# A change to a kernel

A Trainium2 kernel in Tile. Each change is traced through the code before it is run; then its result is given, and at the end why.

## The inputs

From the reference program:

~~~python
D_MODEL = 1024
BATCH = 1
SEQ = 1024
DEPTH = 1
N_MEM = 256
D_MIX = D_MODEL
D_A = D_MIX // 4
D_B = D_MIX // 4
D_C = D_MIX // 2
H_A = 4
H_B = 4
H_C = 4
DH_A = D_A // H_A
DH_B = D_B // H_B
DH_C = D_C // H_C
CHUNK = 128
CONV_B = 31
CONV_C = 4
CONV_F = 3
N_XHEADS = 4
DH_X = D_MODEL // N_XHEADS
D_FF = ((8 * D_MODEL // 3 + 255) // 256) * 256
D_IN = 2 * D_A + 2 * D_B + 2 * D_C + 2 * H_C
RMS_EPS = 1e-6
LN_EPS = 1e-5
kernel_name = "hybrid_gmlp_conformer_mlstm_trunk"
_drawn_inputs = setup_inputs
def setup_inputs(seed: int = 0) -> dict:
    key = jax.random.key(seed)
    ks = iter(jax.random.split(key, 48))
    def nrm(shape, scale):
        return jax.random.normal(next(ks), shape, jnp.float32) * scale
    L = DEPTH
    return {
        "x": nrm((BATCH, SEQ, D_MODEL), 1.0),
        "mem": nrm((BATCH, N_MEM, D_MODEL), 1.0),
        "norm_mix_g": 1.0 + nrm((L, D_MODEL), 0.02),
        "w_in": nrm((L, D_MODEL, D_IN), D_MODEL ** -0.5),
        "b_igate": nrm((L, H_C), 0.1),
        "b_fgate": jax.random.uniform(next(ks), (L, H_C), jnp.float32, 3.0, 6.0),
        "ln_a_g": 1.0 + nrm((L, D_A), 0.02),
        "ln_a_b": nrm((L, D_A), 0.02),
        "w_s": nrm((L, H_A, CHUNK, CHUNK), CHUNK ** -0.5),
        "b_s": 1.0 + nrm((L, H_A, CHUNK), 0.1),
        "conv_b_w": nrm((L, CONV_B, D_B), CONV_B ** -0.5),
        "conv_b_b": nrm((L, D_B), 0.02),
        "gn_b_g": 1.0 + nrm((L, D_B), 0.02),
        "gn_b_b": nrm((L, D_B), 0.02),
        "conv_c_w": nrm((L, CONV_C, D_C), CONV_C ** -0.5),
        "conv_c_b": nrm((L, D_C), 0.02),
        "w_q_c": nrm((L, H_C, DH_C, DH_C), DH_C ** -0.5),
        "w_k_c": nrm((L, H_C, DH_C, DH_C), DH_C ** -0.5),
        "w_v_c": nrm((L, H_C, DH_C, DH_C), DH_C ** -0.5),
        "hn_c_g": 1.0 + nrm((L, D_C), 0.02),
        "skip_c": 1.0 + nrm((L, D_C), 0.02),
        "w_out": nrm((L, D_MIX, D_MODEL), D_MIX ** -0.5),
        "norm_x_g": 1.0 + nrm((L, D_MODEL), 0.02),
        "norm_mem_g": 1.0 + nrm((L, D_MODEL), 0.02),
        "w_xq": nrm((L, D_MODEL, D_MODEL), D_MODEL ** -0.5),
        "w_xkv": nrm((L, D_MODEL, 2 * D_MODEL), D_MODEL ** -0.5),
        "w_xo": nrm((L, D_MODEL, D_MODEL), D_MODEL ** -0.5),
        "norm_ffn_g": 1.0 + nrm((L, D_MODEL), 0.02),
        "w_up": nrm((L, D_MODEL, 2 * D_FF), D_MODEL ** -0.5),
        "conv_f_w": nrm((L, CONV_F, D_FF), CONV_F ** -0.5),
        "conv_f_b": nrm((L, D_FF), 0.02),
        "w_down": nrm((L, D_FF, D_MODEL), D_FF ** -0.5),
        "final_g": 1.0 + nrm((D_MODEL,), 0.02),
    }
def setup_inputs(seed=0):
    import zlib
    import numpy as np
    out = dict(_drawn_inputs(seed))
    spreads = {}
    factors = {'norm_mix_g': 2.946,
     'b_igate': 192.335,
     'ln_a_g': 8.0,
     'ln_a_b': 8.0,
     'conv_b_b': 5.063,
     'gn_b_g': 8.0,
     'gn_b_b': 8.0,
     'conv_c_b': 4.638,
     'hn_c_g': 8.0,
     'skip_c': 8.0,
     'norm_x_g': 8.0,
     'norm_mem_g': 8.0,
     'norm_ffn_g': 13.346,
     'conv_f_b': 16.62,
     'final_g': 20.624}
    for name, (base, spread) in spreads.items():
        noise = np.random.default_rng([zlib.crc32(name.encode()), seed]).standard_normal(out[name].shape)
        drawn = base * np.exp(spread * noise) if base else spread * noise
        out[name] = __import__('jax').numpy.asarray(drawn.astype(out[name].dtype))
    for name, factor in factors.items():
        out[name] = (out[name] * factor).astype(out[name].dtype)
    return out
~~~

## The kernel

This version passes the check below. Parts that the changes do not touch are left out, as marked.

~~~python
from contextlib import ExitStack
import concourse.bass as bass
from concourse import mybir
from concourse.masks import make_identity
F32 = mybir.dt.float32
F32R = mybir.dt.float32r
AF = mybir.ActivationFunctionType
ALU = mybir.AluOpType
AX = mybir.AxisListType
PSUM = bass.MemoryType.PSUM
P = 128
D = 1024
KT = D // P
S = 1024
TN = 512
WARM = 11
TB = 512
NB = S // TB
NM = 256
NCH = S // P
HC = 4
# ... lines 22 to 27 stand in the diff
OUT_A, OUT_B = 6, 2
T4, T2 = 6, 4
YA, YB, YH = 4, 2, 4
SEQ = [("v",), ("gates",), ("conv", 0), ("conv", 1), ("head", 0), ("head", 1), ("out", 0), ("norm", 0),
       ("head", 2), ("u", 0), ("out", 1), ("out", 2), ("u", 1), ("norm", 1), ("head", 3), ("out", 3)]
TILES = dict(conv=lambda j: [4 + j, 6 + j], v=lambda: [2, 3], head=lambda j: [8 + j], out=lambda j: [12 + j],
             u=lambda j: [j])
XLOAD = [2, 3, 5, 7, 8, 9, 10, 11]
C_MIX, C_X, C_MEM, C_FFN, C_FIN = 0, 8, 16, 24, 32
# ... lines 37 to 39 left out
C_CCW = C_GNB + 2
# ... lines 41 to 43 left out
C_CBB = C_SKIP + 4
C_CFW = C_CBB + 2
C_CFB = C_CFW + 3 * NFF
C_GATE = C_CFB + NFF
C_LNG = C_GATE + 8
C_LNB = C_LNG + 2
C_BS = C_LNB + 2
C_BM = C_BS + 256
C_SG = C_BM + 8
C_SN = C_SG + 2
# ... lines 54 to 61 stand in the diff
        i = len(self.made)
        nc = self.nc
        src = self.srcs[i]
# ... lines 65 to 73 stand in the diff
            lo = self.pool.tile([P, 1088], F32R, tag="wlo", name=f"wlo{i}")
        if len(src.shape) == 3:
            parts = [(slice(0, src.shape[1] * src.shape[2]), src)]
        elif i == 0:
            parts = [(slice(0, 512), src[:, 0:512]), (slice(512, 1024), src[:, 512:1024])]
        else:
            parts = [(slice(0, src.shape[1]), src)]
        for j, (s, part) in enumerate(parts):
            dst = raw[:, s]
            if len(src.shape) == 3:
                dst = dst.rearrange("p (x m) -> p x m", x=src.shape[1])
            nc.sync.dma_start(out=dst, in_=part)
            for f in between[j:j + 1]:
                f()
            eng = nc.vector.tensor_copy if i == 0 else nc.scalar.copy
            eng(out=hi[:, s], in_=raw[:, s])
            nc.vector.tensor_tensor(out=lo[:, s], in0=raw[:, s], in1=hi[:, s].bitcast(F32), op=ALU.subtract)
        self.made.append((hi, lo))
    @staticmethod
    def small(src):
        return len(src.shape) == 3
    def fill(self):
        while len(self.made) < len(self.srcs):
            if sum(not self.small(src) for src in self.srcs[self.at:len(self.made)]) > self.ahead:
                break
            self._issue()
    def next(self):
        self.fill()
        self.at += 1
        return self.made[self.at - 1]
def trunk(ctx, tc, a, outT, outN):
    nc = tc.nc
    mm = nc.tensor.matmul
    V, A, G = nc.vector, nc.scalar, nc.gpsimd
# ... lines 108 to 114 stand in the diff
    def acc_ps(name):
        return pacc.tile([P, TB], F32, tag="acc", name=name)
    def ms_ps(name):
        return pms.tile([P, TB], F32, tag="ms", name=name)
    start = ExitStack()
    sp = start.enter_context(tc.tile_pool(name="start", bufs=1))
    cst = const.tile([P, C_ALL], F32, name="cst")
    nc.sync.dma_start(out=cst[:, 0:C_CBW], in_=a["cst"][:, 0:C_CBW])
# ... lines 123 to 134 stand in the diff
        pair = [2 * hd, 2 * hd + 1]
        ksrc = [kvd[4 * hd:4 * hd + 2].rearrange("x p m -> p x m")] + [a["w_xqT"][i] for i in pair]
        vsrc = [kvd[4 * hd + 2:4 * hd + 4].rearrange("x p m -> p x m")] + [a["w_xo"][i] for i in pair]
        if hd == 0:
            wo = [a["w_out"][n] for n in range(8)]
# ... lines 140 to 152 stand in the diff
    def split(hi, lo, src):
        A.copy(out=hi, in_=src)
        V.tensor_tensor(out=lo, in0=src, in1=hi.bitcast(F32), op=ALU.subtract)
    mhl = (sp.tile([P, KT, NM], F32R, name="mhi"), sp.tile([P, KT, NM], F32R, name="mlo"))
    def split_mem(ks):
        for k in ks:
            splitg(mhl[0][:, k], mhl[1][:, k], memT[:, k], col(C_MEM + k))
    def load_mem(k):
        nc.sync.dma_start(out=memT[:, k:k + 2], in_=msrc[:, k:k + 2])
    st.raws, st.nraw = sp, 4
    ones = const.tile([P, P], F32, name="ones")
    V.memset(ones, 1.0)
    ps = ms_ps("warm")
    for i in range(WARM):
        mm(ps[:, 0:P], lhsT=ones, rhs=ones, start=True, stop=True)
    scr = sp.tile([P, 1], F32, name="scr")
    A.activation(out=scr, in_=ones[:, 0:1], func=AF.Identity)
    split_mem(range(0, 2))
    st._issue([lambda: (load_mem(2), split_mem([2, 3])), lambda: (load_mem(4), split_mem([4, 5]))])
    st._issue()
# ... lines 173 to 175 left out
    ident = const.tile([P, P], F32, name="ident")
    make_identity(nc, ident)
    onesr = const.tile([P, P], F32R, name="onesr")
    V.tensor_copy(out=onesr, in_=ones)
    mhalf = const.tile([P, 32], F32, name="mhalf")
    V.memset(mhalf, -0.5)
    def mm3(ps, w, x, ws, xs, first, last):
        mm(ps, lhsT=ws(w[0]), rhs=xs(x[0]), start=first, stop=False)
        mm(ps, lhsT=ws(w[0]), rhs=xs(x[1]), start=False, stop=False)
        mm(ps, lhsT=ws(w[1]), rhs=xs(x[0]), start=False, stop=last)
    def gemm(ps, w, x, ks=range(KT)):
        ks = list(ks)
        for i, k in enumerate(ks):
            mm3(ps, w, x, lambda t: t[:, k * P:(k + 1) * P], lambda t: t[:, k, :], i == 0, i == len(ks) - 1)
    def rstd(dst, src, mul, eps, n, pool):
        t = pool.tile([P, 32], F32, tag="rstd", name="rstd", bufs=2)
        V.tensor_scalar(out=t[:, :n], in0=src, scalar1=mul, scalar2=eps, op0=ALU.mult, op1=ALU.add)
        G.tensor_tensor(out=dst, in0=t[:, :n], in1=mhalf[:, :n], op=ALU.pow)
    def sumsq(acc, src, first, pool, eng=G):
        if first:
            A.activation(out=acc, in_=src, func=AF.Square)
        else:
            n = acc.shape[-1]
            sq = pool.tile([P, TB], F32, tag="sq", name="sq", bufs=2)
            A.activation(out=sq[:, :n], in_=src, func=AF.Square)
            eng.tensor_tensor(out=acc, in0=acc, in1=sq[:, :n], op=ALU.add)
    def rms_tok(rs, acc, nt, pool):
        ps = ms_ps("ssq")
        for t in range(nt):
            mm(ps[:, t:t + 1], lhsT=acc[:, t * P:(t + 1) * P], rhs=ones[:, 0:1], start=True, stop=True)
        rstd(rs, ps[:, 0:nt], 1.0 / D, EPS_RMS, nt, pool)
    def rms_bc(dst, rs, nt, pool, tag="sq"):
        rh = pool.tile([P, 4], F32R, tag="rh", name="rh")
        rl = pool.tile([P, 4], F32, tag="rl", name="rl")
        V.tensor_copy(out=rh[:, 0:nt], in_=rs)
        V.tensor_tensor(out=rl[:, 0:nt], in0=rs, in1=rh[:, 0:nt].bitcast(F32), op=ALU.subtract)
        ps = ms_ps("rsb")
        for i, r in enumerate((rh.bitcast(F32), rl)):
            dg = pool.tile([P, 4, P], F32R, tag=tag, name="dg", bufs=2 if tag == "sq" else T2)
            for t in range(nt):
                V.tensor_scalar(out=dg[:, t], in0=ident, scalar1=r[:, t:t + 1], scalar2=None, op0=ALU.mult)
            mm(ps[:, :nt * P], lhsT=onesr, rhs=dg[:, 0:nt, :].rearrange("p t c -> p (t c)"), start=i == 0, stop=i == 1)
        if dst is None:
            return ps[:, :nt * P]
        A.copy(out=dst, in_=ps[:, :nt * P])
    x = [big.tile([P, KT, TB], F32, tag="b16", name=f"x{b}") for b in range(NB)]
# ... lines 222 to 228 left out
    rsb = const.tile([P, NB, TB], F32, name="rsb")
    hn = [(big.tile([P, KT, TB], F32R, tag="b16", name=f"h1hi{b}"),
           big.tile([P, KT, TB], F32R, tag="b16", name=f"h1lo{b}")) for b in range(NB)]
    sqx = [sp.tile([P, TB], F32, name=f"sqx{b}") for b in range(NB)]
    wait = []
    for n in range(16):
# ... lines 235 to 242 left out
        ps = acc_ps("kv")
        gemm(ps[:, :NM], w, mhl)
        def put(n=n, ps=ps):
            kv = rsb[:, n // 2 % 2, n % 2 * NM:(n % 2 + 1) * NM]
            V.tensor_tensor(out=kv, in0=ps[:, :NM], in1=rsmb, op=ALU.mult)
            nc.scalar.dma_start(out=kvd[4 * (n % 8 // 2) + 2 * (n // 8) + n % 2], in_=kv)
        wait.append(put)
        if n == 1:
            rms_tok(rsm, sqm, 2, sp)
        if n == 2:
            rms_bc(rsmb, rsm, 2, sp)
        if n > 1:
            for f in wait:
                f()
            wait = []
        if n == 12:
            st.raws, st.nraw = wst, 2
        if n - 2 in XLOAD:
            k = XLOAD.index(n - 2)
            for b in range(NB):
                splitg(hn[b][0][:, k], hn[b][1][:, k], x[b][:, k], col(C_MIX + k))
# ... lines 264 to 279 stand in the diff
    V.tensor_scalar(out=cst[:, HALF0:HALF1], in0=cst[:, HALF0:HALF1], scalar1=0.5, scalar2=None, op0=ALU.mult)
    start.close()
    mix = ExitStack()
    mp = mix.enter_context(tc.tile_pool(name="mix", bufs=2))
    def t4(name, bufs=None):
        return mp.tile([P, 1040], F32, tag="t4", name=name, bufs=T4)
    def t2(name):
        return mp.tile([P, TB], F32, tag="t2", name=name, bufs=T2)
    for h in range(4):
        G.affine_select(out=wsT[:, h], in_=wsT[:, h], pattern=[[1, P]], compare_op=ALU.is_ge, fill=0.0,
                        base=0, channel_multiplier=-1)
    y = [big.tile([P, KT, TB], F32, tag="b16", name=f"y{b}") for b in range(NB)]
    def small(name, n, p=P, bufs=1):
        return mp.tile([p, n], F32, name=name, bufs=bufs)
    emt, atok, wg, dec = small("emt", 32), small("atok", 32), small("wg", 32), small("dec", 32)
    mb = small("mb", 64)
    Mb = mp.tile([64, NCH, P], F32R, name="Mb", bufs=1)
    def blockrows(dst, src):
        n = src.shape[0]
        V.tensor_tensor(out=dst, in0=src[:, None, :].to_broadcast([n, NCH, P]),
# ... lines 300 to 304 left out
        A.activation(out=lab, in_=ftok, func=AF.Abs)
        A.activation(out=lab, in_=lab, func=AF.Exp, scale=-1.0)
        A.activation(out=lab, in_=lab, func=AF.Ln, bias=ones[:, 0:1])
        V.tensor_scalar(out=lmn, in0=ftok, scalar1=0.0, scalar2=None, op0=ALU.min)
        V.tensor_tensor(out=lf, in0=lmn, in1=lab, op=ALU.subtract)
        yield
        ps = ms_ps("grow")
# ... lines 312 to 314 left out
        A.copy(out=grow, in_=ps[0:32, 0:256])
        gx = t2("gx")
        bc, ar, cm, Mr = (gx[0:32, i * P:(i + 1) * P] for i in range(4))
        V.tensor_tensor_scan(out=bc, data0=ones[0:32, :], data1=grow[:, P:], initial=0.0, op0=ALU.mult, op1=ALU.add)
        V.tensor_tensor(out=ar, in0=grow[:, 0:P], in1=bc, op=ALU.subtract)
        V.tensor_tensor_scan(out=cm, data0=ar, data1=ar, initial=-3.0e38, op0=ALU.max, op1=ALU.max)
        yield
        ps = ms_ps("r1")
# ... lines 323 to 325 left out
        A.copy(out=r1, in_=ps[0:1, 0:64])
# ... lines 327 to 332 left out
        V.tensor_copy(out=r2[:, 0:32].rearrange("p (h c) -> p h c", c=8)[:, :, 1:8],
                      in_=mnx.rearrange("p (h c) -> p h c", c=8)[:, :, 0:7])
        V.tensor_tensor(out=r2[:, 32:64], in0=r2[:, 0:32], in1=r1[:, 32:64], op=ALU.max)
        yield
        ps = ms_ps("mb")
        mm(ps[:, 0:64], lhsT=ones[0:1, :], rhs=r2, start=True, stop=True)
        A.copy(out=mb, in_=ps[:, 0:64])
        ps = ms_ps("mc")
        mm(ps[0:32, 0:1], lhsT=r2[:, 0:32], rhs=ones[0:1, 0:1], start=True, stop=True)
        mcol = small("mcol", 1, 32)
        A.copy(out=mcol, in_=ps[0:32, 0:1])
        V.tensor_scalar(out=Mr, in0=cm, scalar1=mcol, scalar2=None, op0=ALU.max)
        V.tensor_tensor(out=bc, in0=bc, in1=Mr, op=ALU.add)
        yield
        ps = ms_ps("tk")
        nc.tensor.transpose(ps[:, 0:32], bc, ident[0:32, 0:32])
        nc.tensor.transpose(ps[:, 32:64], ar, ident[0:32, 0:32])
        A.activation(out=emt, in_=ps[:, 0:32], func=AF.Exp, scale=-1.0)
        A.copy(out=atok, in_=ps[:, 32:64])
        V.tensor_tensor(out=wg, in0=atok, in1=mb[:, 32:64], op=ALU.subtract)
        A.activation(out=wg, in_=wg, func=AF.Exp)
        V.tensor_tensor(out=dec, in0=mb[:, 0:32], in1=mb[:, 32:64], op=ALU.subtract)
        A.activation(out=dec, in_=dec, func=AF.Exp)
        Mh = mp.tile([32, P], F32R, tag="mhgh", name="Mh", bufs=1)
        V.tensor_copy(out=Mh, in_=Mr)
        blockrows(Mb[0:32], Mh.bitcast(F32))
        V.tensor_tensor(out=Mr, in0=Mr, in1=Mh.bitcast(F32), op=ALU.subtract)
# ... lines 360 to 381 left out
        V.tensor_tensor(out=dst, in0=ps, in1=rsb[:, b], op=ALU.mult)
    def silu2(dst, u, th):
        V.scalar_tensor_tensor(out=dst, in0=th, scalar=1.0, in1=u, op0=ALU.add, op1=ALU.mult)
    def head(j):
# ... lines 386 to 396 left out
        for b in range(NB):
            u = y[b][:, 4 + j]
            for k in range(4):
                src, wk = xc[:, b * TB + k:b * TB + k + TB], col(C_CCW + 4 * j + k)
# ... lines 401 to 433 left out
        for b in range(NB):
# ... lines 435 to 437 left out
            wi = t2("wi")
            c0 = 1 if b == 0 else 0
            for c in range(c0, 4):
                r = r0 + 4 * b + c
                A.activation(out=wi[:, c * P:(c + 1) * P], in_=ps[:, c * P:(c + 1) * P], func=AF.Exp,
                             bias=mb[:, r:r + 1])
# ... lines 444 to 449 left out
            for c in range(4):
                r = r0 + 4 * b + c
                A.activation(out=wt[:, c * P:(c + 1) * P], in_=ps[:, c * P:(c + 1) * P], func=AF.Exp,
                             bias=atok[:, r:r + 1])
# ... lines 454 to 464 left out
        for g0, g1 in ((0, 3), (3, 6), (6, 8)):
# ... lines 466 to 489 left out
    def head_out(j, oc, oc_evac, num3, mv):
# ... lines 491 to 494 left out
        V.scalar_tensor_tensor(out=dm, in0=den, scalar=-1.0, in1=den, op0=ALU.mult, op1=ALU.max)
        V.tensor_tensor(out=dm, in0=dm, in1=emt[:, r0:r0 + 8], op=ALU.max)
        V.reciprocal(out=dm, in_=dm)
        vr = mp.tile([P, NCH], F32, tag="vr", name="vr")
        V.tensor_tensor(out=vr, in0=mv[:, :, 1], in1=dm, op=ALU.mult)
        V.tensor_tensor(out=vr, in0=vr, in1=dm, op=ALU.mult)
        rr = mp.tile([P, NCH], F32, tag="rr", name="rr")
        rstd(rr, vr, 1.0, EPS_LN, NCH, mp)
        V.tensor_tensor(out=rr, in0=rr, in1=dm, op=ALU.mult)
        mr = mp.tile([P, NCH], F32, tag="mr", name="mr")
        V.scalar_tensor_tensor(out=mr, in0=mv[:, :, 0], scalar=-1.0, in1=rr, op0=ALU.mult, op1=ALU.mult)
        for c in range(NCH):
            A.activation(out=num3[:, c, 0:P], in_=num3[:, c, 0:P], func=AF.Identity, scale=rr[:, c:c + 1],
                         bias=mr[:, c:c + 1])
# ... lines 509 to 522 left out
    gr = small("gr", 16)
# ... lines 524 to 527 left out
        V.tensor_copy(out=geo[:, j, 0:1], in_=col(c0))
        V.tensor_tensor(out=geo[:, j, 1:16], in0=cst[:, c0 + 2:c0 + 31:2], in1=cst[:, c0 + 1:c0 + 31:2], op=ALU.add)
    def cb(name):
        return mp.tile([P, 1056], F32, tag="cb", name=name, bufs=4)
    def pairs(v):
        return v.rearrange("p (m e) -> p m e", e=2)
    def conv_b(j):
        at = cb("a")
        yp = cb("yp")
        X = [yp[:, 0:528], yp[:, 528:1056]]
# ... lines 538 to 550 left out
        bias = col(C_CBB + j)
        u = [pairs(y[b][:, 2 + j]) for b in range(NB)]
        def taps(dst, src, ws, first=None):
# ... lines 554 to 573 left out
    def conv_b_out(j):
        def mean(b):
# ... lines 576 to 579 left out
            sq = mp.tile([P, TB], F32, tag="tb", name="gsq", bufs=1)
# ... lines 581 to 587 left out
        def finish_b():
            for b in range(NB):
                sq = mean(b)
# ... lines 591 to 603 left out
                g = mp.tile([P, 1040], F32R, tag="t4", name="Gb", bufs=T4)[0:16, 0:S]
# ... lines 605 to 620 left out
    def gmlp():
# ... lines 622 to 654 left out
        ps = ms_ps("ws")
# ... lines 656 to 673 left out
        def finish_a():
            for _ in range(YA):
                yield
            for b in range(NB):
# ... lines 678 to 680 left out
    def gmlp_out(j, b, ps):
        t = t2("gl")
        scaled(t, b, ps)
        A.activation(out=t, in_=t, func=AF.Gelu)
        V.tensor_tensor(out=y[b][:, j], in0=t, in1=y[b][:, j], op=ALU.mult)
    made = {}
    def make_head(j):
        made[j] = head(j)
    steps = dict(conv=conv_b, norm=conv_b_out, v=gmlp, gates=lambda: staged(gating()), head=make_head,
                 out=lambda j: head_out(j, *made[j]), u=lambda j: ztile(lambda b, ps: gmlp_out(j, b, ps)))
    for name, *arg in SEQ:
        steps[name](*arg)
# ... lines 693 to 698 stand in the diff
    def new_hl(name, b):
        return (big.tile([P, KT, TB], F32R, tag="b16", name=f"{name}hi{b}"),
                big.tile([P, KT, TB], F32R, tag="b16", name=f"{name}lo{b}"))
    def resid(b, n, ps, s=slice(0, TB)):
        V.tensor_tensor(out=h[b][:, n, s], in0=h[b][:, n, s], in1=ps, op=ALU.add)
    def sq_tile(pool, name):
        return pool.tile([P, TB], F32, tag="sqa", name=name, bufs=2)
    korder = [6, 1, 0, 2, 4, 5, 7, 3]
    rs2 = const.tile([P, NCH], F32, name="rs2")
    rsn = const.tile([P, NCH], F32, name="rsn")
    yhl, h, h2 = [], [], []
    def split_y(b, i):
        k = korder[i]
        split(yhl[b][0][:, k], yhl[b][1][:, k], y[b][:, k])
    def split_h(b, n):
        splitg(h2[b][0][:, n], h2[b][1][:, n], h[b][:, n], col(C_X + n))
    def make_A(hd):
        kT = st.next()
        At = (ap.tile([P, KT, NM], F32R, tag="Ahi", name=f"Ahi{hd}", bufs=1),
# ... lines 718 to 720 left out
            ps = ms_ps("A")
# ... lines 722 to 728 left out
    def make_B(hd):
# ... lines 730 to 732 left out
        pss = [ms_ps("B0"), ms_ps("B1"), acc_ps("B2"), acc_ps("B3")]
# ... lines 734 to 739 left out
        for i, ps in enumerate(pss):
# ... lines 741 to 748 left out
    h.append(big.tile([P, KT, TB], F32, tag="b16", name="h0"))
# ... lines 750 to 753 left out
        V.tensor_scalar(out=rsn[:, bs], in0=rs2[:, bs], scalar1=-1.0 / 16, scalar2=None, op0=ALU.mult)
        V.tensor_scalar(out=rs2[:, bs], in0=rs2[:, bs], scalar1=1.0 / 16, scalar2=None, op0=ALU.mult)
    sq2 = []
    for b in range(NB):
# ... lines 758 to 778 left out
        if b == 0:
            h.append(big.tile([P, KT, TB], F32, tag="b16", name="h1"))
    for n in range(KT):
        split_h(1, n)
    pending = []
    def catch_up():
        todo, pending[:] = pending[:], []
        for f in todo:
            f()
    def scores(b, At, hook=None):
        pT = (ap.tile([P, 2, TB], F32R, tag="phi", name="phi"), ap.tile([P, 2, TB], F32R, tag="plo", name="plo"))
        pt = []
        for t2 in range(2):
# ... lines 792 to 806 left out
            for i in range(2):
                tt = 4 * b + 2 * t2 + i
                A.activation(out=pr[:, i], in_=ps3[:, i], func=AF.Exp, scale=rs2[:, tt:tt + 1], bias=mx[:, i:i + 1],
                             accum_out=sm[:, i:i + 1])
# ... lines 811 to 825 left out
    def att_out(b, Bt, pT, last=None, hook=None):
        for n in range(KT):
            if n in (1, 7):
                catch_up()
            if n == 5 and hook is not None:
                hook()
            ps = acc_ps("ao")
            for m in range(2):
                mm3(ps, Bt, pT, lambda t: t[:, m, n * P:(n + 1) * P], lambda t: t[:, m, :], m == 0, m == 1)
            resid(b, n, ps)
            if last is not None:
                last(b, n)
    pT = [scores(0, At), scores(1, At, lambda: scales2(1, sq2[1]))]
    for hd in range(1, NXH):
        An = make_A(hd)
        catch_up()
        npT = []
        for b in range(NB):
            att_out(b, Bt, pT[b])
# ... lines 845 to 984 stand in the diff
    f = {k: np.asarray(v) for k, v in inp.items()}
    o = {}
    def cols(v):
        return v.reshape(-1, P).T
    def ntiles(w):
        k, n = w.shape
        return np.ascontiguousarray(w.reshape(k // P, P, n // P, P).transpose(2, 1, 0, 3)).reshape(n // P, P, k)
    def full(v):
        return np.broadcast_to(v, (P,) + v.shape).reshape(P, -1)
    o["xT"] = np.ascontiguousarray(f["x"][0].T)
    o["memT"] = np.ascontiguousarray(f["mem"][0].T)
    w_in = f["w_in"][0]
    o["w_in"] = ntiles(w_in[:, :2048])
    vg = np.concatenate([w_in[:, 256:512], w_in[:, 2048:2056]], 1)
    o["w_vg"] = np.ascontiguousarray(vg.reshape(2, 4, P, 264).transpose(0, 2, 1, 3)).reshape(2, P, 1056)
    o["w_out"] = ntiles(f["w_out"][0])
    o["w_xkv"] = ntiles(f["w_xkv"][0])
    o["w_up"] = ntiles(f["w_up"][0])
# ... lines 1003 to 1008 stand in the diff
    gates = np.concatenate([f["b_igate"][0], f["b_fgate"][0]])
    parts = [
        cols(f["norm_mix_g"][0]), cols(f["norm_x_g"][0]), cols(f["norm_mem_g"][0]), cols(f["norm_ffn_g"][0]),
        cols(f["final_g"]),
        f["conv_b_w"][0].reshape(31, 2, P).transpose(2, 1, 0).reshape(P, 62),
        cols(f["gn_b_g"][0]), cols(f["gn_b_b"][0]),
        f["conv_c_w"][0].reshape(4, 4, P).transpose(2, 1, 0).reshape(P, 16),
        cols(f["conv_c_b"][0]), cols(f["hn_c_g"][0]), cols(f["skip_c"][0]), cols(f["conv_b_b"][0]),
        f["conv_f_w"][0].reshape(3, NFF, P).transpose(2, 1, 0).reshape(P, 3 * NFF),
        cols(f["conv_f_b"][0]),
        full(gates), cols(f["ln_a_g"][0]), cols(f["ln_a_b"][0]),
        np.repeat(f["b_s"][0].reshape(2, 2, P), 64, axis=1).transpose(1, 0, 2).reshape(P, 256),
    ]
    r = np.arange(P)
    parts += [np.equal.outer(r % 8, np.arange(8)), np.equal.outer(r // 8, np.arange(2)),
              -1 * np.equal.outer(r // 8 % 4, np.arange(4))]
    parts = [np.asarray(v, np.float32) for v in parts]
    o["gfin"] = np.ascontiguousarray(full(f["final_g"]))
    o["cst"] = np.ascontiguousarray(np.concatenate(parts, axis=1))
    return o
def kernel(**inputs):
# ... lines 1030 to 1038 left out
    outN = nc.dram_tensor("outN", (TN, D), F32, kind="ExternalOutput").ap()
# ... lines 1040 to 1045 left out
~~~

## The check

Each version is built for the chip and then run in the instruction-level simulator with its race detector on. The run must end, and the outputs must be finite and agree with the reference within bounds. A version can fail by a data race, a semaphore race, a deadlock, NaN or inf, wrong values, a read of memory that it has not written, or a refusal by the build. The simulator fills memory that was never written with NaN and refuses most reads of bytes that still belong to an earlier tile. Tile gives a tile its slot at its first write; tiles of one tag take their slots in the order in which the code first writes them, while other ready work may be reordered; a deadlock over slots is found when the kernel is built.

## Change 1, to the kernel above

~~~diff
--- before.py
+++ after.py
@@ -22,6 +22,8 @@
 NXH = 4
 FF = 2816
 NFF = FF // P
+NCK = 2
+NST = 8 * NCK
 EPS_RMS = 1e-6
 EPS_LN = 1e-5
 LATER = 400
@@ -54,8 +56,8 @@
 C_ALL = C_SN + 4
 HALF0, HALF1 = C_CBW, C_CBB
 class Stream:
-    def __init__(self, nc, pool, tail, srcs, ahead):
-        self.nc, self.pool, self.tail, self.srcs, self.ahead = nc, pool, tail, srcs, ahead
+    def __init__(self, nc, pool, srcs, ahead):
+        self.nc, self.pool, self.srcs, self.ahead = nc, pool, srcs, ahead
         self.made, self.at = [], 0
         self.raws, self.nraw = pool, 2
     def _issue(self, between=()):
@@ -65,9 +67,6 @@
         raw = self.raws.tile([P, 1056], F32, tag="raw", name=f"raw{i}", bufs=self.nraw)
         if self.small(src):
             both = self.side.tile([P, 2, 512], F32R, tag="side", name=f"w{i}", bufs=1)
-            hi, lo = both[:, 0], both[:, 1]
-        elif i >= len(self.srcs) - 2:
-            both = self.tail.tile([P, 2, 1024], F32R, tag="b16", name=f"w{i}")
             hi, lo = both[:, 0], both[:, 1]
         else:
             hi = self.pool.tile([P, 1088], F32R, tag="whi", name=f"whi{i}")
@@ -108,7 +107,10 @@
     const = ctx.enter_context(tc.tile_pool(name="const", bufs=1))
     const.tile([P, 24], F32, name="pad")
     big = ctx.enter_context(tc.tile_pool(name="big", bufs=6))
-    wst = ctx.enter_context(tc.tile_pool(name="wst", bufs=3))
+    wstack = ExitStack()
+    wst = wstack.enter_context(tc.tile_pool(name="wst", bufs=3))
+    mixc = ExitStack()
+    mconst = mixc.enter_context(tc.tile_pool(name="mconst", bufs=1))
     pacc = ctx.enter_context(tc.tile_pool(name="pacc", bufs=4, space=PSUM))
     pms = ctx.enter_context(tc.tile_pool(name="pms", bufs=4, space=PSUM))
     dram = ctx.enter_context(tc.tile_pool(name="dram", bufs=1, space=bass.MemoryType.DRAM))
@@ -123,12 +125,11 @@
     memT = sp.tile([P, KT, NM], F32, name="memT")
     msrc = a["memT"].rearrange("(k p) m -> p k m", p=P)
     nc.sync.dma_start(out=memT[:, 0:2], in_=msrc[:, 0:2])
-    wsT = const.tile([P, 4, P], F32, name="wsT")
+    wsT = mconst.tile([P, 4, P], F32, name="wsT")
     def col(c):
         return cst[:, c:c + 1]
     kvd = dram.tile([16, P, NM], F32, name="kvd")
     zorder = [n for name, *arg in SEQ if name in TILES for n in TILES[name](*arg)]
-    ngr = NFF // 2
     srcs = [a["w_xkv"][n] for n in range(16)]
     srcs += [a["w_in"][n] if n not in (2, 3) else a["w_vg"][n - 2] for n in zorder]
     for hd in range(NXH):
@@ -140,13 +141,7 @@
             srcs += wo[:OUT_A] + ksrc + wo[OUT_A:] + wo[:OUT_B] + vsrc + wo[OUT_B:]
         else:
             srcs += ksrc + vsrc
-    for g in range(ngr + 1):
-        if g < ngr:
-            for f in (2 * g, 2 * g + 1):
-                srcs += [a["w_up"][f], a["w_up"][NFF + f]]
-        if g > 0:
-            srcs += [a["w_down"][f] for f in (2 * g - 2, 2 * g - 1)]
-    st = Stream(nc, wst, big, srcs, 2)
+    st = Stream(nc, wst, srcs, 2)
     def splitg(hi, lo, src, g):
         A.activation(out=hi, in_=src, func=AF.Identity, scale=g)
         V.scalar_tensor_tensor(out=lo, in0=src, scalar=g, in1=hi.bitcast(F32), op0=ALU.mult, op1=ALU.subtract)
@@ -264,16 +259,16 @@
                 sumsq(sqx[b], x[b][:, k], k == 0, sp)
     for b in range(NB):
         rms_tok(rs1[:, 4 * b:4 * b + 4], sqx[b], 4, sp)
-    blk64 = const.tile([P, P], F32, name="blk64")
+    blk64 = mconst.tile([P, P], F32, name="blk64")
     V.memset(blk64, 0.0)
     V.memset(blk64[0:64, 0:64], 1.0 / 64)
     V.memset(blk64[64:128, 64:128], 1.0 / 64)
     bm = cst[0:32, C_BM:C_BM + 8]
-    selg = const.tile([16, P], F32R, name="selg")
+    selg = mconst.tile([16, P], F32R, name="selg")
     for g in range(2):
         V.tensor_scalar(out=selg[:, 64 * g:64 * g + 64], in0=ones[0:16, 0:64], scalar1=cst[0:16, C_SG + g:C_SG + g + 1],
                         scalar2=None, op0=ALU.mult)
-    seln = const.tile([64, 4, P], F32R, name="seln")
+    seln = mconst.tile([64, 4, P], F32R, name="seln")
     for h in range(4):
         V.tensor_scalar(out=seln[:, h], in0=ones[0:64, :], scalar1=cst[0:64, C_SN + h:C_SN + h + 1], scalar2=None,
                         op0=ALU.mult)
@@ -693,6 +688,7 @@
     while deferred:
         flush()
     mix.close()
+    mixc.close()
     att = ExitStack()
     ap = att.enter_context(tc.tile_pool(name="att", bufs=2))
     st.side = ap
@@ -845,140 +841,357 @@
             npT.append(scores(b, An))
         Bt = make_B(hd)
         pT = npT
-    h3, sq3 = [], []
+    hd = [[dram.tile([P, TB], F32, name=f"hd{b}{n}") for n in range(KT)] for b in range(NB)]
+    sq3 = [rsb[:, b] for b in range(NB)]
     rs3 = const.tile([P, NCH], F32, name="rs3")
     def scales3(b, pool, queue):
         bs = slice(4 * b, 4 * b + 4)
         rms_tok(rs3[:, bs], sq3[b], 4, pool)
         queue.append(lambda: rms_bc(rsb[:, b], rs3[:, bs], 4, pool))
     def last(b, n):
-        splitg(h3[b][0][:, n], h3[b][1][:, n], h[b][:, n], col(C_FFN + n))
+        nc.sync.dma_start(out=hd[b][n], in_=h[b][:, n])
         sumsq(sq3[b], h[b][:, n], n == 0, ap)
     for b in range(NB):
-        h3.append(new_hl("h3", b))
-        sq3.append(rsb[:, b])
         att_out(b, Bt, pT[b], last, (lambda: scales3(0, ap, pending)) if b == 1 else None)
     catch_up()
+    scales3(1, ap, pending)
+    catch_up()
     att.close()
+    wstack.close()
     ffn = ExitStack()
+    opx = ffn.enter_context(tc.tile_pool(name="opx", bufs=1))
     fp = ffn.enter_context(tc.tile_pool(name="ffn", bufs=2))
     rs4 = const.tile([P, 4], F32, name="rs4")
-    def down(ws, gt):
-        for b in range(NB):
-            for n in range(KT):
-                ps = acc_ps("d")
-                for i, w in enumerate(ws):
-                    mm3(ps, w, gt, lambda t: t[:, n * P:(n + 1) * P], lambda t: t[:, i, b * TB:(b + 1) * TB],
-                        i == 0, i == 1)
-                resid(b, n, ps)
-        take_up()
-        take_up()
-    def down_last(ws, gts):
-        sqa = sq_tile(fp, "sqf")
+    HB = TB
+    W2 = dict(P1=("A", 0), P2=("A", 1), P6=("S", 0), P5=("S", 1), P7=("R", 0), P3=("R", 1), P4=("Z", 0))
+    BANK = dict(P1="X", P2="X", P6="Y", P7="Y", P4="Y", P5="Z", P3="Z")
+    def op_tile(name, extra=False):
+        t = (opx if extra else big).tile([P, 2, 4, HB], F32R, tag="x16" if extra else "b16", name=name)
+        return t[:, 0], t[:, 1]
+    def fill_op(op, src, k0=0, k1=4):
+        A.copy(out=op[0][:, k0:k1], in_=src)
+        V.tensor_tensor(out=op[1][:, k0:k1], in0=src, in1=op[0][:, k0:k1].bitcast(F32), op=ALU.subtract)
+    class Unit:
+        def __init__(self, name, load, take):
+            self.name, self.load, self.take = name, load, take
+            self.w, self.ps = {}, {}
+        def fetch(self):
+            self.raw = [fp.tile([P, 2, HB], F32, tag="raw", name=f"r{self.name}{i}", bufs=3) for i in range(2)]
+            for i in range(2):
+                self.load(i, self.raw[i])
+        def part(self, key, src, n):
+            t = fp.tile([P, 2, n, HB], F32R, tag=f"w{n}", name=f"w{key}{self.name}", bufs=4 if n == 2 else 1)
+            A.copy(out=t[:, 0], in_=src)
+            V.tensor_tensor(out=t[:, 1], in0=src, in1=t[:, 0].bitcast(F32), op=ALU.subtract)
+            self.w[key] = t
+        def prep_a(self):
+            self.part("A", self.raw[0], 2)
+        def prep_s(self):
+            r, v = self.raw
+            s = fp.tile([P, 2, HB], F32, tag="s", name="s")
+            V.tensor_tensor(out=s[:, 1], in0=v[:, 0], in1=v[:, 1], op=ALU.add)
+            V.tensor_tensor(out=s[:, 0], in0=s[:, 1], in1=r[:, 0], op=ALU.subtract)
+            self.part("S", s, 2)
+            self.s = s
+        def prep_r(self):
+            r, v = self.raw
+            s = fp.tile([P, 2, HB], F32, tag="s", name="s")
+            V.tensor_tensor(out=s[:, 0], in0=r[:, 0], in1=v[:, 0], op=ALU.subtract)
+            V.tensor_tensor(out=s[:, 1], in0=r[:, 1], in1=self.s[:, 0], op=ALU.subtract)
+            self.part("R", s, 2)
+        def prep_z(self):
+            self.part("Z", self.raw[1][:, 1:2], 1)
+        def prod(self, p, op):
+            bank = BANK[p]
+            first = p in ("P1", "P6", "P5")
+            if first:
+                self.ps[bank] = ms_ps(f"{bank}{self.name}") if bank == "Z" else acc_ps(f"{bank}{self.name}")
+            ps = self.ps[bank]
+            key, i = W2[p]
+            w = self.w[key][:, :, i]
+            n = op[0].shape[1]
+            for k in range(n):
+                for j, (wi, xi) in enumerate(((0, 0), (0, 1), (1, 0))):
+                    mm(ps, lhsT=w[:, wi, k * P:(k + 1) * P], rhs=op[xi][:, k], start=first and k == 0 and j == 0,
+                       stop=k == n - 1 and j == 2, skip_group_check=True)
+            self.take(self, p)
+    def u_tile(name):
+        return fp.tile([P, HB], F32, tag="u", name=name, bufs=4)
+    def sums(u, p, c11, c12, c21, c22):
+        ps = u.ps[BANK[p]]
+        if p == "P1":
+            u.p1 = u_tile("p1")
+            A.copy(out=u.p1, in_=ps)
+        elif p == "P6":
+            u.u2 = u_tile("u2")
+            V.tensor_tensor(out=u.u2, in0=u.p1, in1=ps, op=ALU.add)
+        elif p == "P7":
+            u.u3 = u_tile("u3")
+            V.tensor_tensor(out=u.u3, in0=u.p1, in1=ps, op=ALU.add)
+            V.tensor_tensor(out=c22(), in0=u.u3, in1=u.ps["Z"], op=ALU.add)
+        elif p == "P2":
+            A.copy(out=c11(), in_=ps)
+        elif p == "P4":
+            V.tensor_tensor(out=c21(), in0=u.p1, in1=ps, op=ALU.add)
+        elif p == "P3":
+            V.tensor_tensor(out=c12(), in0=u.u2, in1=ps, op=ALU.add)
+    ORDER = ["P1", "P6", "P5", "P7", "P2", "P4", "P3"]
+    ups = ExitStack()
+    up = ups.enter_context(tc.tile_pool(name="up", bufs=2))
+    gp = up.tile([P, 2 + S], F32, name="gp", bufs=1)
+    G.memset(gp[:, 0:2], 0.0)
+    gd = [{p: dram.tile([P, 4, HB], F32, name=f"gd{c}{p}") for p in ORDER} for c in range(NCK)]
+    gr = [dram.tile([P, S], F32, name=f"gr{f}") for f in range(NST, NFF)]
+    gate = {}
+    def glu(f):
+        cv = up.tile([P, S], F32, tag="cv", name="cv")
+        A.activation(out=cv, in_=gp[:, 0:S], func=AF.Identity, scale=col(C_CFW + 3 * f), bias=col(C_CFB + f))
+        for k in (1, 2):
+            V.scalar_tensor_tensor(out=cv, in0=gp[:, k:k + S], scalar=col(C_CFW + 3 * f + k), in1=cv,
+                                   op0=ALU.mult, op1=ALU.add)
+        A.activation(out=cv, in_=cv, func=AF.Gelu)
+        V.tensor_tensor(out=cv, in0=cv, in1=gate[f], op=ALU.mult)
+        if f >= NST:
+            nc.sync.dma_start(out=gr[f - NST], in_=cv)
+            return
+        gate[f] = cv
+        if f % 2 == 1:
+            c, m = f // 8, f % 8 // 2
+            b11, b12 = gate[f - 1][:, 0:HB], gate[f - 1][:, HB:]
+            b21, b22 = cv[:, 0:HB], cv[:, HB:]
+            def put(p, t):
+                nc.sync.dma_start(out=gd[c][p][:, m], in_=t)
+            def t_tile(name):
+                return up.tile([P, HB], F32, tag="t", name=name, bufs=3)
+            put("P1", b11)
+            put("P2", b21)
+            put("P3", b22)
+            t1, t2 = t_tile("t1"), t_tile("t2")
+            V.tensor_tensor(out=t1, in0=b12, in1=b11, op=ALU.subtract)
+            V.tensor_tensor(out=t2, in0=b22, in1=t1, op=ALU.subtract)
+            put("P5", t1)
+            put("P6", t2)
+            t4 = t_tile("t4")
+            V.tensor_tensor(out=t4, in0=b21, in1=t2, op=ALU.subtract)
+            put("P4", t4)
+            t3 = t_tile("t3")
+            V.tensor_tensor(out=t3, in0=b22, in1=b12, op=ALU.subtract)
+            put("P7", t3)
+    def up_unit(f):
+        def load(i, raw):
+            nc.sync.dma_start(out=raw.rearrange("p a b -> p (a b)"), in_=a["w_up"][f + i * NFF])
+        def val():
+            if f not in gate:
+                gate[f] = up.tile([P, S], F32, tag="val", name="val", bufs=1)
+            return gate[f]
+        def take(u, p):
+            sums(u, p, lambda: gp[:, 2:2 + HB], lambda: gp[:, 2 + HB:2 + S], lambda: val()[:, 0:HB],
+                 lambda: val()[:, HB:S])
+            if p == "P3":
+                glu(f)
+        return Unit(f"u{f}", load, take)
+    units = [up_unit(f) for f in range(NFF)]
+    def norm(b, n):
+        V.scalar_tensor_tensor(out=h[b][:, n], in0=h[b][:, n], scalar=col(C_FFN + n), in1=rsb[:, b],
+                               op0=ALU.mult, op1=ALU.mult)
+    def tsub(out, x, y):
+        V.tensor_tensor(out=out, in0=x, in1=y, op=ALU.subtract)
+    ops = {}
+    units[0].fetch()
+    units[0].prep_a()
+    units[0].prep_s()
+    units[0].prep_r()
+    units[0].prep_z()
+    units[1].fetch()
+    units[1].prep_a()
+    halves = ((0, 2), (2, 4))
+    lo4, hi4 = slice(0, 4), slice(4, 8)
+    ops["P1"], ops["P2"] = op_tile("oB11"), op_tile("oB21")
+    for q, p in ((0, "P1"), (4, "P2")):
+        for k0, k1 in halves:
+            for n in range(q + k0, q + k1):
+                norm(0, n)
+            fill_op(ops[p], h[0][:, q + k0:q + k1], k0, k1)
+    for p in ("P1", "P2"):
+        for u in units[0:2]:
+            u.prod(p, ops[p])
+    ops["P5"] = op_tile("oT1")
+    for k0, k1 in halves:
+        for n in range(k0, k1):
+            norm(1, n)
+        tsub(h[0][:, k0:k1], h[1][:, k0:k1], h[0][:, k0:k1])
+        fill_op(ops["P5"], h[0][:, k0:k1], k0, k1)
+    units[1].prep_s()
+    for u in units[0:2]:
+        u.prod("P5", ops["P5"])
+    ops["P3"], ops["P6"] = op_tile("oB22"), op_tile("oT2", True)
+    for k0, k1 in halves:
+        for n in range(4 + k0, 4 + k1):
+            norm(1, n)
+        fill_op(ops["P3"], h[1][:, 4 + k0:4 + k1], k0, k1)
+        tsub(h[1][:, k0:k1], h[1][:, 4 + k0:4 + k1], h[1][:, k0:k1])
+        tsub(h[1][:, 4 + k0:4 + k1], h[1][:, 4 + k0:4 + k1], h[0][:, k0:k1])
+        fill_op(ops["P6"], h[1][:, 4 + k0:4 + k1], k0, k1)
+    t4s = []
+    for k0, k1 in halves:
+        t4 = up.tile([P, 2, HB], F32, tag="cv", name="t4")
+        tsub(t4, h[0][:, 4 + k0:4 + k1], h[1][:, 4 + k0:4 + k1])
+        t4s.append(t4)
+    ops["P7"] = op_tile("oT3")
+    for k0, k1 in halves:
+        fill_op(ops["P7"], h[1][:, k0:k1], k0, k1)
+    ops["P4"] = op_tile("oT4")
+    for (k0, k1), t4 in zip(halves, t4s):
+        fill_op(ops["P4"], t4, k0, k1)
+    u0, u1 = units[0:2]
+    u0.prod("P6", ops["P6"])
+    u1.prep_r()
+    u1.prod("P6", ops["P6"])
+    u0.prod("P7", ops["P7"])
+    u1.prep_z()
+    units[2].fetch()
+    units[2].prep_a()
+    u0.prod("P4", ops["P4"])
+    u0.prod("P3", ops["P3"])
+    u1.prod("P7", ops["P7"])
+    units[2].prep_s()
+    units[2].prep_r()
+    units[2].prep_z()
+    u1.prod("P4", ops["P4"])
+    u1.prod("P3", ops["P3"])
+    def run(u, nxt, ops, hooks={}):
+        for p in ORDER:
+            u.prod(p, ops[p])
+            if nxt is not None:
+                if p == "P1":
+                    nxt.fetch()
+                    nxt.prep_a()
+                elif p == "P5":
+                    nxt.prep_s()
+                elif p == "P2":
+                    nxt.prep_r()
+                elif p == "P4":
+                    nxt.prep_z()
+            if p in hooks:
+                hooks[p]()
+    def down_unit(c, j):
+        def load(i, raw):
+            nc.sync.dma_start(out=raw.rearrange("p a b -> p (a b)"), in_=a["w_dn"][c, j + 4 * i])
+        def take(u, p):
+            made = {}
+            def out(b, n):
+                def f():
+                    made[b, n] = dn.tile([P, HB], F32, tag="c", name="c", bufs=3)
+                    return made[b, n]
+                return f
+            sums(u, p, out(0, j), out(1, j), out(0, j + 4), out(1, j + 4))
+            for (b, n), t in made.items():
+                G.dma_start(out=hd[b][n], in_=t, accum_op=ALU.add)
+        return Unit(f"d{c}{j}", load, take)
+    dunits = [down_unit(c, j) for c in range(NCK) for j in range(4)]
+    for f in range(2, NFF):
+        run(units[f], units[f + 1] if f + 1 < NFF else dunits[0], ops)
+    ups.close()
+    dns = ExitStack()
+    dn = dns.enter_context(tc.tile_pool(name="dn", bufs=2))
+    def next_op(c, p, extra):
+        raw = dn.tile([P, 4, HB], F32, tag="braw", name="braw")
+        nc.sync.dma_start(out=raw, in_=gd[c][p])
+        op = op_tile(f"g{c}{p}", extra)
+        fill_op(op, raw)
+        return op
+    for c in range(NCK):
+        ops = {p: next_op(c, p, p == "P6") for p in ORDER}
+        for j in range(4):
+            i = 4 * c + j
+            run(dunits[i], dunits[i + 1] if i + 1 < len(dunits) else None, ops)
+    dns.close()
+    fin = ExitStack()
+    fe = fin.enter_context(tc.tile_pool(name="fin", bufs=2))
+    ws, gts = [], []
+    NR = NFF - NST
+    for i in range(NR):
+        if i % 2 == 0:
+            gts.append(big.tile([P, 2, 2, S], F32R, tag="b16", name="gt"))
+        raw = fp.tile([P, 2, HB], F32, tag="raw", name="rw", bufs=3)
+        w1 = raw.rearrange("p a b -> p (a b)")
+        nc.sync.dma_start(out=w1, in_=a["w_down"][NST + i])
+        t = (fe if i >= 4 else fp).tile([P, 2, 2, HB], F32R, tag="w2", name="wf", bufs=2 if i >= 4 else 4)
+        w = t.rearrange("p a b c -> p a (b c)")
+        A.copy(out=w[:, 0], in_=w1)
+        V.tensor_tensor(out=w[:, 1], in0=w1, in1=w[:, 0].bitcast(F32), op=ALU.subtract)
+        ws.append((w[:, 0], w[:, 1]))
+        raw = fp.tile([P, 2, HB], F32, tag="raw", name="rg", bufs=3)
+        g1 = raw.rearrange("p a b -> p (a b)")
+        nc.sync.dma_start(out=g1, in_=gr[i])
+        gt = gts[-1]
+        A.copy(out=gt[:, 0, i % 2], in_=g1)
+        V.tensor_tensor(out=gt[:, 1, i % 2], in0=g1, in1=gt[:, 0, i % 2].bitcast(F32), op=ALU.subtract)
+    gts = [(g[:, 0], g[:, 1]) for g in gts]
+    h = [big.tile([P, KT, TB], F32, tag="b16", name=f"hf{b}") for b in range(NB)]
+    for b in range(NB):
         for n in range(KT):
-            ps = acc_ps("d")
-            for i, w in enumerate(ws):
-                mm3(ps, w, gts[i // 2], lambda t: t[:, n * P:(n + 1) * P], lambda t: t[:, i % 2, 0:TB], i == 0, i == 3)
-            resid(0, n, ps)
-            sumsq(sqa, h[0][:, n], n == 0, fp)
-        gfin = fp.tile([P, 2 + S], F32, tag="gp", name="gfin")[:, 0:D]
-        nc.sync.dma_start(out=gfin, in_=a["gfin"])
-        ht = big.tile([P, 4, D], F32, tag="b16", name="ht")
-        later.append(lambda: finish(sqa))
-        for i in range(4):
-            for f in range(2):
-                ps = ms_ps("ht")
-                for c in range(4):
-                    nc.tensor.transpose(ps[:, c * P:(c + 1) * P], h[1][:, 4 * f + c, i * P:(i + 1) * P], ident)
-                A.copy(out=ht[:, i, f * TB:(f + 1) * TB], in_=ps)
-        for i in range(4):
-            t = TB + i * P
-            ss = fp.tile([P, 5], F32, tag="ss", name="ss")
-            cuts = [0, 512, 1024] if i < 3 else [0, 512, 768, 1024]
-            for f, (f0, f1) in enumerate(zip(cuts, cuts[1:])):
-                ps = acc_ps("dn")[:, 0:f1 - f0]
-                for j, w in enumerate(ws):
-                    mm3(ps, gts[j // 2], w, lambda v: v[:, j % 2, t:t + P], lambda v: v[:, f0:f1], j == 0, j == 3)
-                hs = ht[:, i, f0:f1]
-                V.tensor_tensor(out=hs, in0=hs, in1=ps, op=ALU.add)
-                sq = fp.tile([P, TB], F32, tag="sq", name="sq", bufs=2)
-                A.activation(out=sq[:, 0:f1 - f0], in_=hs, func=AF.Square, accum_out=ss[:, f:f + 1])
-                V.tensor_scalar(out=ss[:, 3:4], in0=ss[:, f:f + 1], scalar1=1.0 / D,
-                                scalar2=EPS_RMS if f == 0 else ss[:, 3:4], op0=ALU.mult, op1=ALU.add)
-                if f == 0:
-                    V.tensor_tensor(out=hs, in0=hs, in1=gfin[:, f0:f1], op=ALU.mult)
-                take_up()
-            G.tensor_tensor(out=ss[:, 4:5], in0=ss[:, 3:4], in1=mhalf[:, 0:1], op=ALU.pow)
-            h0, h1 = ht[:, i, 0:TB], ht[:, i, TB:D]
-            A.activation(out=h0, in_=h0, func=AF.Copy, scale=ss[:, 4:5])
-            nc.sync.dma_start(out=outN[i * P:(i + 1) * P, 0:TB], in_=h0)
-            V.scalar_tensor_tensor(out=h1, in0=h1, scalar=ss[:, 4:5], in1=gfin[:, TB:D], op0=ALU.mult, op1=ALU.mult)
-            nc.sync.dma_start(out=outN[i * P:(i + 1) * P, TB:D], in_=h1)
+            nc.sync.dma_start(out=h[b][:, n], in_=hd[b][n])
+    later = []
+    def take_up():
+        todo, later[:] = later[:], []
+        for f in todo:
+            f()
     def finish(sqa):
-        rms_tok(rs4, sqa, 4, fp)
+        rms_tok(rs4, sqa, 4, fe)
         o = big.tile([P, KT, TB], F32, tag="b16", name="o")
         def write():
-            ps = rms_bc(None, rs4, 4, fp)
+            ps = rms_bc(None, rs4, 4, fe)
             for n in range(KT):
                 V.scalar_tensor_tensor(out=o[:, n], in0=h[0][:, n], scalar=col(C_FIN + n), in1=ps,
                                        op0=ALU.mult, op1=ALU.mult)
                 nc.sync.dma_start(out=outT[n * P:(n + 1) * P], in_=o[:, n])
         later.append(write)
-    later = []
-    def take_up():
-        todo, later[:] = later[:], []
-        for f in todo:
-            f()
-    def up(g):
-        gt = (fp.tile([P, 2, S], F32R, tag="ghi", name="ghi"), fp.tile([P, 2, S], F32R, tag="glo", name="glo"))
-        for i in range(2):
-            f = 2 * g + i
-            gp = fp.tile([P, 2 + S], F32, tag="gp", name="gp")
-            G.memset(gp[:, 0:2], 0.0)
-            cv = fp.tile([P, S], F32, tag="cv", name="cv")
-            wg_, wv = st.next(), None
-            def gate(b):
-                ps = acc_ps("ug")
-                gemm(ps, wg_, h3[b])
-                take_up()
-                V.tensor_tensor(out=gp[:, 2 + b * TB:2 + (b + 1) * TB], in0=ps, in1=rsb[:, b], op=ALU.mult)
-                cb = cv[:, b * TB:(b + 1) * TB]
-                for k in range(3):
-                    src, wk = gp[:, b * TB + k:b * TB + k + TB], col(C_CFW + 3 * f + k)
-                    if k == 0:
-                        V.tensor_scalar(out=cb, in0=src, scalar1=wk, scalar2=col(C_CFB + f), op0=ALU.mult, op1=ALU.add)
-                    else:
-                        V.scalar_tensor_tensor(out=cb, in0=src, scalar=wk, in1=cb, op0=ALU.mult, op1=ALU.add)
-                A.activation(out=cb, in_=cb, func=AF.Gelu)
-                V.tensor_tensor(out=cb, in0=cb, in1=rsb[:, b], op=ALU.mult)
-            def value(b):
-                cb = cv[:, b * TB:(b + 1) * TB]
-                ps = acc_ps("uv")
-                gemm(ps, wv, h3[b])
-                take_up()
-                V.tensor_tensor(out=cb, in0=ps, in1=cb, op=ALU.mult)
-                split(gt[0][:, i, b * TB:(b + 1) * TB], gt[1][:, i, b * TB:(b + 1) * TB], cb)
-            gate(0)
+    sqa = fe.tile([P, TB], F32, name="sqf", bufs=1)
+    for q in range(2):
+        pss = [(acc_ps if n % 2 else ms_ps)("d") for n in range(4)]
+        for i, w in enumerate(ws):
+            for n in range(4):
+                m = 4 * q + n
+                mm3(pss[n], w, gts[i // 2], lambda t: t[:, m * P:(m + 1) * P], lambda t: t[:, i % 2, 0:TB],
+                    i == 0, i == NR - 1)
+        for n in range(4):
+            resid(0, 4 * q + n, pss[n])
+            sumsq(sqa, h[0][:, 4 * q + n], q + n == 0, fe)
+    gfin = fp.tile([P, 2, HB], F32, tag="raw", name="gfin", bufs=3).rearrange("p a b -> p (a b)")
+    nc.sync.dma_start(out=gfin, in_=a["gfin"])
+    ht = opx.tile([P, 4, D], F32, tag="x16", name="ht")
+    later.append(lambda: finish(sqa))
+    for i in range(4):
+        for f in range(2):
+            ps = ms_ps("ht")
+            for c in range(4):
+                nc.tensor.transpose(ps[:, c * P:(c + 1) * P], h[1][:, 4 * f + c, i * P:(i + 1) * P], ident)
+            A.copy(out=ht[:, i, f * TB:(f + 1) * TB], in_=ps)
+    for i in range(4):
+        t = TB + i * P
+        ss = fe.tile([P, 5], F32, tag="ss", name="ss")
+        cuts = [0, 512, 1024] if i < 3 else [0, 512, 768, 1024]
+        for f, (f0, f1) in enumerate(zip(cuts, cuts[1:])):
+            ps = acc_ps("dn")[:, 0:f1 - f0]
+            for j, w in enumerate(ws):
+                mm3(ps, gts[j // 2], w, lambda v: v[:, j % 2, t:t + P], lambda v: v[:, f0:f1], j == 0, j == NR - 1)
+            hs = ht[:, i, f0:f1]
+            V.tensor_tensor(out=hs, in0=hs, in1=ps, op=ALU.add)
+            sq = u_tile("sqn")
+            A.activation(out=sq[:, 0:f1 - f0], in_=hs, func=AF.Square, accum_out=ss[:, f:f + 1])
+            V.tensor_scalar(out=ss[:, 3:4], in0=ss[:, f:f + 1], scalar1=1.0 / D,
+                            scalar2=EPS_RMS if f == 0 else ss[:, 3:4], op0=ALU.mult, op1=ALU.add)
             if f == 0:
-                wv = st.next()
-                value(0)
-                gate(1)
-            else:
-                gate(1)
-                wv = st.next()
-                value(0)
-            value(1)
-        return gt
-    later.append(lambda: scales3(1, fp, later))
-    prev = None
-    for g in range(ngr):
-        gt = up(g)
-        if g == ngr - 1:
-            ws = [st.next() for _ in range(2)]
-            down_last(ws + [st.next() for _ in range(2)], [prev, gt])
-        elif prev is not None:
-            down([st.next() for _ in range(2)], prev)
-        prev = gt
+                V.tensor_tensor(out=hs, in0=hs, in1=gfin[:, f0:f1], op=ALU.mult)
+            take_up()
+        G.tensor_tensor(out=ss[:, 4:5], in0=ss[:, 3:4], in1=mhalf[:, 0:1], op=ALU.pow)
+        h0, h1 = ht[:, i, 0:TB], ht[:, i, TB:D]
+        A.activation(out=h0, in_=h0, func=AF.Copy, scale=ss[:, 4:5])
+        nc.sync.dma_start(out=outN[i * P:(i + 1) * P, 0:TB], in_=h0)
+        V.scalar_tensor_tensor(out=h1, in0=h1, scalar=ss[:, 4:5], in1=gfin[:, TB:D], op0=ALU.mult, op1=ALU.mult)
+        nc.sync.dma_start(out=outN[i * P:(i + 1) * P, TB:D], in_=h1)
+    fin.close()
     ffn.close()
 def lay_out(inp):
     import numpy as np
@@ -1003,6 +1216,8 @@
     o["w_xqT"] = np.ascontiguousarray(f["w_xq"][0].T).reshape(8, P, D)
     o["w_xo"] = np.ascontiguousarray(f["w_xo"][0]).reshape(8, P, D)
     o["w_down"] = np.ascontiguousarray(f["w_down"][0]).reshape(NFF, P, D)
+    o["w_dn"] = np.ascontiguousarray(
+        f["w_down"][0][:NST * P].reshape(NCK, 4, 2, P, KT, P).transpose(0, 4, 3, 2, 1, 5)).reshape(NCK, KT, P, D)
     o["w_qkv"] = np.ascontiguousarray(
         np.stack([f["w_q_c"][0].transpose(0, 2, 1), f["w_k_c"][0].transpose(0, 2, 1), f["w_v_c"][0]], 2))
     o["w_sT"] = np.ascontiguousarray(f["w_s"][0].transpose(2, 0, 1))
~~~

### Trace

1. The diff in order.
- Constants `NCK = 2`, `NST = 16`. `Stream` loses `tail`, so the last two weights no longer take `b16` tiles.
- `wst` moves to a closable stack. `wsT`, `blk64`, `selg`, `seln` move to `mconst`, closed after `mix`.
- FFN sources leave `srcs`.
- `last` now stores `h` to DRAM tiles `hd` and takes sums of squares into `rsb`; both `scales3` calls run before `att.close()`.
- The FFN is rewritten as seven-product units: `opx` (tag `x16`), `fp` (tags `raw`, `w2`, `w1`, `s`, `u`), `up` (`gp`, `cv`, `val`, `t`), `dn` (`braw`, `c`), `fin`. PSUM banks X and Y come from `acc`, Z from `ms`.
- Up units 0 and 1 are interleaved at the start; units 2 to 21 run singly. The down units accumulate to `hd` by DMA, and a tail handles 6 hidden tiles.
- `lay_out` adds `w_dn`.

2. Algebra. Do the seven products give the block product? With S1=A21+A22, S2=S1-A11, S3=A11-A21, S4=A12-S2 and T1=B12-B11, T2=B22-T1, T3=B22-B12, T4=B21-T2: Y holds P6, then P6+P7, then P6+P7+P4. `u.u2` is P1+P6; `u.u3` is P1+P6+P7; c22 adds Z=P5; c21 is P1 plus the full Y; c12 is u2 plus P5+P3. `prep_s` and `prep_r` build S1, S2, S3, S4 in the slots `W2` names. The identity holds.

3. PSUM accumulation flags. `start=first and k == 0 and j == 0`, with `first` for P1, P6, P5, so one clearing matmul opens each bank, and P2, P7, P4, P3 add to set bits. The reads between are reads of a partial sum, which the Trainium skill's PSUM page allows when synchronised. So each later matmul into Y or Z has to wait for the earlier read of that bank. This ordering matters in step 6.

4. Space during the FFN, in bytes per partition. `big` 6 x 16384 = 98304; `opx` 16384; `fp` 12288 (`raw`) + 32768 (`w2`) + 4096 (`w1`) + 8192 (`s`) + 8192 (`u`) = 65536. The largest guest is `fin`: 16384 + 4096 + 2048 and about 450 of small tiles, near 22980; `up` is near 22560. The printed `const` tiles come to about 8060: `cst` about 2048, `rsb` 4096, three 512 tiles and small ones. The sum is about 211260 against about 208 KiB. Nothing printed exceeds the limit.

5. Slots of `b16` at the start of the FFN. `h[0]`, `h[1]`, oB11, oB21, oT1, oB22 make six. oT3 needs a seventh: `h[0]` is last read by `tsub(t4, h[0]..., h[1]...)`, emitted earlier, so its slot comes free. oT4 reads `t4s` from `cv` and takes `h[1]`'s slot after oT3's fill. oT2 sits in `x16`. This closes.
   Tag `w2`, four slots: u0 A, S, R and u1 A fill it; u1 S follows u0 P2; u1 R follows u0's P5 and P6; unit 2's A can take u1 A's slot. Tag `w1` has one slot, and `u1.prep_z()` comes before `u0.prod("P4", ...)`, which reads u0's Z. That P4 needs nothing from u1's Z, so other ready work can go ahead and free it. It costs a delay, not a cycle.

6. Tag `u`: `fp.tile([P, HB], F32, tag="u", name=name, bufs=4)`. Do four slots suffice for two interleaved units? By hand:
- `u0.prod("P1")`: p1 of u0, slot 1. `u1.prod("P1")`: p1 of u1, slot 2.
- P2 and P5 of both units allocate nothing from `u`.
- `u0.prod("P6")`: u2 of u0, slot 3. `u1.prod("P6")`: u2 of u1, slot 4.
- `u0.prod("P7")`: `u.u3 = u_tile("u3")`, the fifth tile.

   Which of the four can be released before u3 of u0 is written? Each needs all its readers done.
- p1 of u0 is read by `V.tensor_tensor(out=c21(), in0=u.p1, in1=ps, ...)` at P4. That needs u0's P4 matmuls, which write bank Y. They must wait for the reader of Y at P7, `V.tensor_tensor(out=u.u3, in0=u.p1, in1=ps, ...)`, which is the very instruction waiting for a slot.
- u2 of u0 is read at P3, by `in0=u.u2, in1=ps`. The P3 matmuls write bank Z, after `V.tensor_tensor(out=c22(), in0=u.u3, in1=u.ps["Z"], ...)`, which needs u3.
- p1 of u1 is read at u1's P7 and P4. u1's P7 sum writes its own `u3`, a later tile of the same tag, so it comes behind u3 of u0.
- u2 of u1 is read at u1's P3, whose matmuls write u1's Z after u1's c22, which needs u1's u3.

   All four holders wait on u3 of u0, directly or through the tag's order, and u3 of u0 waits on a holder. Reordering ready work does not help, since every edge is a data, bank or slot dependency. Could u3 share p1's slot by being its last reader? No: p1 of u0 still has the P4 read. Could the tag be wider? Only `u_tile` in the printed code uses it, with `bufs=4`. The cycle stands.

7. Would the singly run units have met this? A single unit has p1, u2, u3: three tiles. The next unit's p1 is the fourth and comes after P3 of the previous one. The cycle belongs to the interleaved start alone.

8. A second place: `gp` is one tile with `bufs=1`, made once. In `for p in ("P1", "P2"): for u in units[0:2]`, u0's P2 copies gate tokens 0 to 511 to `gp[:, 2:2 + HB]`, and u1's P2 then copies over the same bytes. `glu(0)`, called only from u0's P3, reads them afterwards. Hidden tile 0 would therefore convolve tile 1's gate for the first half. Those would be finite wrong values, were the kernel to be scheduled. The `val` tile is safe, because u1's P7 is emitted after u0's P3.

9. Remaining places. Down outputs: c12 goes to `out(1, j)` and c21 to `out(0, j + 4)`, matching token halves and feature tiles. The accumulating DMA is on gpsimd, where the Trainium skill's DMA page puts accumulation. `hd` is stored before `norm` scales `h` in place, and the reload into `hf` reads `hd`. In two passes the tail opens eight PSUM tiles `d`, four per pool, each with its own group. No further fault appears.

10. Weighing. The gate overwrite would give wrong values, but only in a run. The slot cycle on tag `u` is certain on every schedule and is met while the kernel is scheduled in the build, before any value exists. The forecast is a deadlock over slots at the first `u3` tile, with the `gp` overwrite as the fault behind it.

Verdict before the run: it deadlocks (chance of passing: 3 in 100).

### Result

The version deadlocked.

~~~text
DeadlockException: Deadlock detected!
Tile wZu1_6331 (needed by I-6332, InstTensorCopy from kernel.py::884) is waiting for a slot of tag 'w1' of pool 'ffn' (bufs=1); all of that tag's slots are held by wZu0_6120.
Tile u3_6327 (needed by I-6328, InstTensorTensor from kernel.py::930) is waiting for a slot of tag 'u' of pool 'ffn' (bufs=4); all of that tag's slots are held by p1_6161, p1_6176, u2_6292, u2_6313.
Tile ru31_6467 (needed by I-6469, InstDMACopy from kernel.py::982) is waiting for a slot of tag 'raw' of pool 'ffn' (bufs=3); all of that tag's slots are held by ru11_6124, ru21_6335, ru30_6466.
Tile wAu3_6470 (needed by I-6471, InstTensorCopy from kernel.py::884) is waiting for a slot of tag 'w2' of pool 'ffn' (bufs=4); all of that tag's slots are held by wAu2_6338, wRu0_6117, wRu1_6297, wRu2_6398.
If the tiles on a line above must be live at the same time, raise bufs= for their tag or give some of them another tag.
  line 1255, in kernel: with tile.TileContext(nc) as tc:
~~~

## Trying a fix

Step 6 found this: `u3_6327` is u0's fifth `u` tile; the holders `p1_6161`, `p1_6176`, `u2_6292`, `u2_6313` are u0's and u1's. The `w1`, `raw` and `w2` lines are delays behind it. Step 8's `gp` overwrite is mended too; step 4's total leaves no 2048-byte fifth slot.

~~~diff
--- before.py
+++ after.py
@@ -1013,7 +1013,7 @@
                 norm(0, n)
             fill_op(ops[p], h[0][:, q + k0:q + k1], k0, k1)
-    for p in ("P1", "P2"):
-        for u in units[0:2]:
-            u.prod(p, ops[p])
+    for u in units[0:2]:
+        u.prod("P1", ops["P1"])
+    units[0].prod("P2", ops["P2"])
     ops["P5"] = op_tile("oT1")
     for k0, k1 in halves:
@@ -1047,5 +1047,4 @@
     u0.prod("P6", ops["P6"])
     u1.prep_r()
-    u1.prod("P6", ops["P6"])
     u0.prod("P7", ops["P7"])
     u1.prep_z()
@@ -1054,4 +1053,6 @@
     u0.prod("P4", ops["P4"])
     u0.prod("P3", ops["P3"])
+    u1.prod("P2", ops["P2"])
+    u1.prod("P6", ops["P6"])
     u1.prod("P7", ops["P7"])
     units[2].prep_s()
~~~

Before u0 ends, `u` holds only p1 of both units, u2 and u3 of u0: four. u1's P6 follows u0's releases, and its P2 follows `glu(0)`, so `gp` stays whole. u1's A holds its `w2` slot longer; unit 2's A can take u0's R slot after P3, without a cycle. No bytes are added. The later down phase and left-out lines, never yet run, remain the risk. Chance of passing: 77 in 100.

The patched version passed the check.

The run confirms that four `u` slots suffice in the new order and that the later phases hold; the patched version was not run on a chip. The patch cures the slot cycle. `u3_6327` is the fifth tile of tag `u`, but only the third that `u0` draws, after its p1 and u2. The left-out lines also stand in the kernel that passed the check at the start, so they had run before; the rewritten FFN had not. `u1`'s P2 and P6 no longer interleave with `u0`'s, and bank X of `u1` stays held longer. No run tested the P2 move alone, so it is not proven that the `gp` overwrite would have failed the check.

## Why change 1 failed

The rule is Tile's: a slot comes free only after its tile's last reader, and a tag is filled in the order in which the code writes its tiles. A tile whose last reader needs a later tile of the same tag therefore cannot make room for it. Before the change the FFN drew nothing from a tag `u`: `up(g)` worked through one hidden tile at a time, with `gp` and `cv` tiles drawn afresh for each.

On a chip. The build stops while the instructions are being ordered, so no program exists and nothing reaches a chip.

The trace in hindsight. The forecast was right. Step 6 decided it: it counted four holders, took `u3` of `u0` as the fifth tile, and followed each holder back to that tile. Step 5's reading of `w1` also holds: the passing run keeps `bufs=1` there and leaves `u1.prep_z()` before `u0`'s P4.

Step 8's second fault was not run, since the build stopped first. The patched version does not have it, because `u1.prod("P2", ops["P2"])` follows `u0.prod("P3", ops["P3"])` and so `glu(0)`. Step 4's total counts only the printed `const` tiles, in round figures; the patch adds no bytes, so the run does not test whether a fifth slot would have fitted.

To carry over. When a change interleaves two units that draw several tiles from one tag, count the live tiles at the first write of each new tile. Where every slot is held, follow each holder's last reader, including bank reuse, to see whether all of them wait for the new tile.
